# A change to a kernel

A Trainium2 kernel in raw Bass. Each change is traced through the code before it is run; then its result is given, and at the end why.

## The inputs

From the reference program:

~~~python
D_MODEL = 1024
BATCH = 1
SEQ = 256
DEPTH = 2
N_Q_HEADS = 8
N_KV_HEADS = 2
HEAD_DIM = 128
Q_GROUP = N_Q_HEADS // N_KV_HEADS
ATTN_WIDTH = N_Q_HEADS * HEAD_DIM
KV_WIDTH = N_KV_HEADS * HEAD_DIM
ROPE_AXIS_DIM = HEAD_DIM // 2
ROPE_THETA = 10000.0
GRID_W = 64
Q_BLOCK = 128
LRU_WIDTH = D_MODEL
LRU_BLOCKS = 8
LRU_BLOCK_W = LRU_WIDTH // LRU_BLOCKS
CONV_WIDTH = 4
CONV_PAD_LEFT = 2
CONV_PAD_RIGHT = 1
LRU_C = 8.0
N_BRANCHES = 2
IN_WIDTH = ATTN_WIDTH + 2 * KV_WIDTH + 2 * LRU_WIDTH + N_BRANCHES * D_MODEL
D_FF = 2816
N_EXPERTS = 8
TOP_K = 2
EXPERT_FF = 3584
N_DENSE = (DEPTH + 1) // 2
N_MOE = DEPTH // 2
N_MOD = 6
NORM_EPS = 1e-6
MEM_LEN = 256
MLA_HEADS = 6
MLA_NOPE = 64
MLA_ROPE = 32
MLA_V = 64
MLA_Q_RANK = 256
MLA_KV_RANK = 128
DIFF_HEADS = 6
DIFF_HD = 32
MOBA_HEADS = 4
MOBA_HD = 64
MOBA_BLOCK = 256
MOBA_TOPK = 3
MOBA_Q_CHUNK = 32
CROSS_HEADS = 4
CROSS_HD = D_MODEL // CROSS_HEADS
D_FF_2 = 4 * D_MODEL
EPS = 1e-6
NEG = -1e30
C_Q = MLA_Q_RANK
def setup_inputs(seed=0):
    out = dict(first_inputs(seed))
    for name, value in second_inputs(seed + 1).items():
        if name != "x":
            out[name + "_2"] = value
    return out
def setup_inputs(seed=0):
    import zlib
    import numpy as np
    out = dict(_drawn_inputs(seed))
    spreads = {}
    factors = {'q_norm_gain': 7.28,
     'k_norm_gain': 8.0,
     'lru_b_a': 8.0,
     'lru_b_x': 7.102,
     'router_b': 5.774,
     'attn_norm_2': 3.421,
     'mla_q_norm_2': 8.0,
     'mla_kv_norm_2': 8.0,
     'diff_lambda_q1_2': 3.888,
     'diff_lambda_k1_2': 8.0,
     'diff_sub_norm_2': 5.497,
     'cross_norm_2': 8.0,
     'mem_norm_2': 8.0,
     'final_norm_2': 2.878}
    for name, (base, spread) in spreads.items():
        noise = np.random.default_rng([zlib.crc32(name.encode()), seed]).standard_normal(out[name].shape)
        drawn = base * np.exp(spread * noise) if base else spread * noise
        out[name] = __import__('jax').numpy.asarray(drawn.astype(out[name].dtype))
    for name, factor in factors.items():
        out[name] = (out[name] * factor).astype(out[name].dtype)
    return out
~~~

## The kernel

This version passes the check below. Parts that the changes do not touch are left out, as marked.

~~~python
from contextlib import ExitStack
import math
import numpy as np
import concourse.bass as bass
from concourse import mybir
F32 = mybir.dt.float32
F32R = mybir.dt.float32r
I32 = mybir.dt.int32
ACT = mybir.ActivationFunctionType
ALU = mybir.AluOpType
X = mybir.AxisListType.X
P = 128
T = 256
TT = T // P
D = 1024
# ... lines 16 to 24 left out
FF, EXPERTS, EFF = 2816, 8, 3584
FT, EFT = FF // P, EFF // P
TOP_K = 2
EXTRA = TOP_K * T // (P + 1)
TURNS = EXPERTS + EXTRA
MLA_H, NOPE, ROPE, MLA_V, QR, KVR = 6, 64, 32, 64, 256, 128
QKD = NOPE + ROPE
DIFF_H, DIFF_HD = 6, 32
# ... lines 33 to 39 left out
A_END = QR + KVR + ROPE
# ... lines 41 to 44 left out
RING_A, RING_B, RING_MIX = 5, 7, 4
GROUPS = EFF // 512
TURN_AT = 4
HI_BUFFERS = 6
# ... lines 49 to 79 left out
N_2, O2_0, CQ_0, CO_0 = len(PIECES_2), 10, 14, 18
# ... lines 81 to 97 left out
    (name, c), half = MIX_ITEMS[n // 2], n % 2
# ... lines 99 to 111 left out
def expert_slots():
# ... lines 113 to 117 left out
    return order + [("down", GROUPS - 1)]
def expert_events():
    events, pieces = [], [(what, g, half) for what, g in expert_slots() for half in range(2)]
    for p, (what, g, half) in enumerate(pieces):
# ... lines 122 to 129 stand in the diff
            events.append(("turn", GROUPS - 1))
# ... lines 131 to 136 stand in the diff
    return [("ck", l, j) for j in range(4)] + [("cv", l, 0, t) for t in range(TT)]
# ... lines 138 to 144 left out
class Tiles:
    def __init__(self):
        self.value, self.who, self.nth, self.bank, self.rotation = {}, {}, {}, {}, []
# ... lines 148 to 228 left out
            self.add(memory_steps(l)[0], "acc")
# ... lines 230 to 266 left out
    def hidden(self, name, at, n):
        for j in range(n + LAG):
            if j < n:
                self.add((name, *at, j), "act" if name == "mlp" else "dve")
            if j >= LAG:
                if j - LAG == n - 1:
                    for i in range(2 * TT - 1):
                        self.add((name + "_down_part", *at, i), "acc")
                self.add((name + "_down", *at, j - LAG), "acc")
# ... lines 276 to 298 stand in the diff
    def attention(self, units, l, b):
# ... lines 300 to 308 left out
                self.add(memory_steps(l)[fill_at(s)], "acc")
# ... lines 310 to 313 left out
    def add(self, key, who):
        self.value[key] = len(self.value) + 1
        self.who[key] = who
        if who != "acc":
            self.bank[key] = len(self.rotation)
            self.rotation.append(key)
            self.count[who] += 1
            self.nth[key] = self.count[who]
# ... lines 322 to 390 left out
        self.first_half, self.slot, self.ready, self.before = [], [], [], []
# ... lines 392 to 394 left out
        for n, key in enumerate(self.items):
# ... lines 396 to 418 left out
        self.at = {key: n for n, key in enumerate(self.items)}
# ... lines 420 to 425 left out
        for half in range(2):
            self.add((name, l, c, half), mix_done_key(l, MIX_AT[name, c] + half))
    def add(self, key, last_read):
        self.items.append(key)
        self.last_read.append(last_read)
# ... lines 431 to 434 left out
    grid_w, theta, half = 64, 10000.0, HD // 4
# ... lines 436 to 442 left out
    half = ROPE // 2
    f = np.float32
    return np.power(f(10000.0), -np.arange(half, dtype=f) / f(half)).astype(f).reshape(1, half)
def program(nc, I, out):
    plan, stream = Tiles(), Stream()
    with ExitStack() as ctx:
        sems = {}
        def sem(name):
            if name not in sems:
                sems[name] = ctx.enter_context(nc.semaphore(name))
            return sems[name]
# ... lines 454 to 547 left out
        hidden_split_moe = rounded("hidden_split_moe", free_at, 2, 512)
# ... lines 549 to 562 left out
        y_hi, y_lo = rounded("y_hi", y_hi_at, 512), rounded("y_lo", y_at, 2, 512)
# ... lines 564 to 566 left out
        weights_hi = rounded("weights_hi", hi_at, HI_BUFFERS, 2048)
# ... lines 568 to 570 left out
        xg_hi, xg_lo = rounded("xg_hi", TT * D, KD, P), rounded("xg_lo", TT * D + KD * P, KD, P)
        xg = Region(TT * D + KD * P, KD * P).cut(KD, P)
        before_me, all_ones = (Region(y_at + i * P, P).cut(P) for i in range(2))
        gain_row = Region(TT * D, D).cut(D)
# ... lines 575 to 612 left out
        ob = two.cut(TT, DIFF_H, 2 * DIFF_HD)
        latent_junk = Region(pipe_at, 4096).cut(TT, DW)
        osq = Region(cross_at, TT * A_END).cut(TT, DIFF_H, 2 * DIFF_HD)
# ... lines 616 to 671 left out
        value = plan.value
        ready = [sem(f"slot{h // 2}_{h % 2}_landed") for h in range(2 * RING_B)]
        pe_done = sem("pe_done")
        emptied = {"act": sem("act_emptied"), "dve": sem("dve_emptied")}
        acc_emptied = sem("acc_emptied")
        def slot_mem(s):
            return ring_mem[:, s, :] if s < RING_A else late_slots[s - RING_A]
        def rest_mem(s):
            return ring_rest[:, s, :] if s < RING_A else late_rest[:, s - RING_A, :]
        def bank(key):
            return ps[:, 4 + plan.bank[key] % 4, :]
        def acc(t, c):
            return ps[:, 2 * t + c, :]
# ... lines 685 to 763 left out
        def extra_turn(eng, table, e, top):
# ... lines 765 to 771 stand in the diff
                    turn(e)
# ... lines 773 to 787 stand in the diff
            what, g, half = moe_pieces[p]
            return stream.at["moe", what, 0, g]
        def piece_cols(mem, p):
            what, g, half = moe_pieces[p]
            return mem[:, half * 2048:(half + 1) * 2048]
        def piece_done(p, e):
            name, g = piece_key(*moe_pieces[p % n_pieces])
            return (value[name, 0, g] - (turn_steps if p < 0 else 0)) + e * turn_steps
# ... lines 796 to 817 left out
        def piece(l, n):
# ... lines 819 to 838 left out
        def _(sp):
            for t in range(TT):
                sp.dma_start(x[:, t], I["x"][0, t * P:(t + 1) * P, :]).then_inc(sem(f"x_landed_{t}"), 16)
            def load(n):
                if stream.items[n][0] == "hold":
                    return
                if stream.before[n]:
                    sp.wait_ge(pe_done, max(value[stream.last_read[b]] for b in stream.before[n]))
                for dst, src in source(stream.items[n]):
                    sp.dma_start(dst, src).then_inc(ready[stream.first_half[n]], 16)
            for n in range(stream.before_experts):
                load(n)
            per_turn = 3 * GROUPS
            slot_per_turn = 16 * per_turn // RING_B
            def load_turn(turn, expert, first):
                for i in range(per_turn):
                    n = stream.before_experts + i
                    s = stream.slot[n]
                    if not first:
                        before = stream.last_read[stream.before[n + per_turn][-1]]
                        sp.wait_ge(pe_done, (value[before] - turn_steps) + turn * turn_steps)
                    elif stream.before[n]:
                        sp.wait_ge(pe_done, max(value[stream.last_read[b]] for b in stream.before[n]))
                    else:
                        sp.wait_ge(sem("lru_dir_done"), 2 * L)
                        sp.wait_ge(sem("xn_ready"), 3 * 2 * L)
                    what, g = expert_slots()[i]
                    dst, src = expert_source(what, expert, g, slot_mem(s))
                    sp.dma_start(dst, src).then_inc(ready[2 * s], 16)
            def skip_turn(e):
                for n in range(stream.before_experts + per_turn - RING_B, stream.before_experts + per_turn):
                    s = stream.slot[n]
                    sp.wait_ge(ready[2 * s], (stream.ready[n] - slot_per_turn) + e * slot_per_turn)
                    sp.sem_inc(ready[2 * s], slot_per_turn)
            load_turn(0, 0, True)
            with sp.Fori(1, EXPERTS) as e:
                load_turn(e, e, False)
            with sp.Fori(EXPERTS, TURNS) as e:
                with sp.If(extra_turn(sp, more, e, 1) > 0):
# ... lines 878 to 883 stand in the diff
                sp.wait_ge(sem("out_ready"), t + 1)
                sp.dma_start(out[0, t * P:(t + 1) * P, :], x[:, t]).then_inc(sem("out_stored"), 16)
            sp.wait_ge(sem("out_stored"), 16 * TT)
        @block.gpsimd
        def _(pool):
            chain = [0]
            def link(ins):
                chain[0] += 1
                ins.then_inc(sem("pool_chain"), 1)
                pool.wait_ge(sem("pool_chain"), chain[0])
            def load(dst, src, name):
                pool.dma_start(dst, src).then_inc(sem(name), 16)
            def wide(row):
                return row.rearrange("(o n) -> o n", o=1).partition_broadcast(P)
# ... lines 898 to 919 left out
            pool.wait_ge(sem("route_constants"), 2)
# ... lines 921 to 928 stand in the diff
            for t in range(TT):
                load(posq_i[:, t:t + 1], I["positions_2"][:, t * P:(t + 1) * P].rearrange("o p -> p o"),
                     "setup2_landed")
            load(inv_freq, I["inv_freq"].partition_broadcast(P), "setup2_landed")
# ... lines 933 to 949 left out
        def _(pe):
            freed_seen = {}
            def open_bank(key):
                n = plan.bank[key]
                if n >= 4:
                    before = plan.rotation[n - 4]
                    who, nth = plan.who[before], plan.nth[before]
# ... lines 957 to 975 left out
            def turn(name, l, src, sem_name, before):
# ... lines 977 to 998 left out
            def project_T(name, l, key, act, tiles, first=0, n=512, ready=None):
                w = wcols(key, n)
                for j in range(tiles):
                    b = open_bank((name, l, first + j))
                    for i in range(2):
                        mm = mm_T(b[:, i * T:(i + 1) * T], w, (2 * j + i) * P, act,
                                  ready=ready if j == i == 0 else None)
# ... lines 1006 to 1245 left out
            for l in range(L):
# ... lines 1247 to 1303 left out
                def down(w, act, m, first, last):
# ... lines 1305 to 1363 left out
            pe.matmul(b[:, 2 * EXPERTS:3 * EXPERTS], all_ones, chosen[:, 0], start=True, stop=False)
            done(pe.matmul(b[:, 2 * EXPERTS:3 * EXPERTS], all_ones, chosen[:, 1], start=False, stop=True))
            base_acc = acc_uses[0]
            def open_at(key_of, e):
# ... lines 1368 to 1374 stand in the diff
                done(pe.matmul(b, hot, y_lo[:, c], start=False, stop=True))
            def gather(open_tile):
                for half in range(2):
                    b = open_tile(half)
                    for i in range(4):
                        k = 4 * half + i
                        for t in range(TT):
# ... lines 1382 to 1388 stand in the diff
                        pe.wait_ge(sem("xg_split_ready"), (p + 1) + e * 2)
                    hi = weights_hi[:, p % HI_BUFFERS].rearrange("p (k n) -> p k n", k=KD // 2)
                    lo = piece_cols(rest_mem(stream.slot[piece_slot(p)]), p).rearrange("p (k n) -> p k n", k=KD // 2)
                    half = moe_pieces[p][2]
                    for i in range(KD // 2):
                        k = half * KD // 2 + i
                        pe.matmul(b, xg_hi[:, k, :], hi[:, i, :], start=(k == 0), stop=False)
                        pe.matmul(b, xg_hi[:, k, :], lo[:, i, :], start=False, stop=False)
                        mm = pe.matmul(b, xg_lo[:, k, :], hi[:, i, :], start=False, stop=(k == KD - 1))
# ... lines 1398 to 1411 stand in the diff
                        at = (2 * half + m) * P
                        for q, (w, sx) in enumerate([(hi, 0), (lo, 0), (hi, 1)]):
                            for c in range(2):
                                mm = pe.matmul(acc(0, c), hidden_split_moe[:, sx, at:at + P],
                                               w[:, m, c * 512:(c + 1) * 512],
# ... lines 1417 to 1423 stand in the diff
                            down(p, g)
# ... lines 1425 to 1428 left out
                    elif kind == "scatter":
                        c = at[0]
                        if c == 0:
                            pe.wait_ge(sem("to_tokens_hot_ready"), 1 + e)
# ... lines 1433 to 1444 stand in the diff
                    else:
                        pe.wait_ge(sem("weighted_ready"), 1 + e)
# ... lines 1447 to 1460 stand in the diff
            for i in range(2 * TT):
                if i < 2:
                    pe.wait_ge(sem("y_split_ready"), 2 * TURNS + i + 1)
                scatter(open_bank(("last_scatter", i)), i // 2, i % 2, last_y_hi[:, i % 2])
            pe.wait_ge(acc_emptied, base_acc + 1 + TURNS)
# ... lines 1466 to 1614 left out
        def _(act):
            chain = [0]
            taken = [0]
            def link(ins):
                chain[0] += 1
                ins.then_inc(sem("act_chain"), 1)
                act.wait_ge(sem("act_chain"), chain[0])
# ... lines 1622 to 1625 left out
            def f(o, i, func, **kw):
                return act.activation(o, i, func, **kw)
# ... lines 1628 to 1662 left out
            def round_2(l, n):
                at, raw, rest, hi = piece_2(l, n)
                act.wait_ge(ready[stream.first_half[at]], stream.ready[at])
                act.wait_ge(pe_done, value[last_in_buffer_2(l, n)])
                f(hi, raw, ACT.Copy).then_inc(sem("rounded_2"), 1)
# ... lines 1668 to 1685 left out
            def attention(units, b, l, scale, beside=None):
                n = len(units)
                probs = probs1 if b == 1 else probs2
                for s in range(n + 3):
                    if beside and 2 <= s < 2 + KD:
                        beside(s - 2)
                    if s < n:
                        for half in range(2 if units[s][0] == "diff" else 1):
# ... lines 1694 to 1696 left out
                            if before in plan.probs_of and plan.probs_of[before][0:2] == (b, l):
                                act.wait_ge(pe_done, value[("PT", *plan.probs_of[before])])
# ... lines 1699 to 1703 left out
                            if b == 2:
# ... lines 1705 to 1712 stand in the diff
                        round_heads(2, l, u, a, a + (2 if a == 6 else 1), "heads_rounded")
# ... lines 1714 to 1721 left out
                    if b == 2 and 0 <= s - 2 < n and s < n:
# ... lines 1723 to 1725 left out
                        if u >= 2:
                            act.wait_ge(pe_done, value["O", b, l, u - 2])
                        empty(f(probsT2[k % 2], src, ACT.Copy), ("PT", b, l, u))
            def load(dst, src, name):
                act.dma_start(dst, src).then_inc(sem(name), 16)
# ... lines 1731 to 1766 left out
            for l in range(L):
                if l:
                    deviation_of_sum(xn, BY_TILE)
                def round_piece(n):
                    at, raw, rest, hi = mix_piece(l, n)
                    act.wait_ge(ready[stream.first_half[at]], stream.ready[at])
                    if n >= HI_MIX:
                        act.wait_ge(pe_done, value[mix_done_key(l, n - HI_MIX)])
                    f(hi, raw, ACT.Copy).then_inc(sem("mix_rounded"), 1)
# ... lines 1776 to 1947 left out
                else:
# ... lines 1949 to 1960 left out
                    for n, (kind, j) in enumerate(steps_ffn):
                        if n + 2 < len(steps_ffn):
                            round_weights(n + 2)
                        if kind == "in":
                            b = full(act, ("ffn", j))
                            if j >= 4:
                                act.wait_ge(emptied["dve"], plan.nth["ffn", j - 4])
# ... lines 1968 to 1974 left out
            scale, shift = modc[:, 1, 3 * KD:4 * KD], modc[:, 1, 2 * KD:3 * KD]
# ... lines 1976 to 2008 stand in the diff
                            act.wait_ge(pe_done, step_at(lambda i: ("moe_gate", i, g), e))
# ... lines 2010 to 2051 stand in the diff
            for t in range(TT):
# ... lines 2053 to 2195 left out
        def _(dve):
            chain = [0]
            taken = [0]
            def link(ins):
                chain[0] += 1
                ins.then_inc(sem("dve_chain"), 1)
                dve.wait_ge(sem("dve_chain"), chain[0])
# ... lines 2203 to 2206 left out
            def tt(o, a, b, op):
                return dve.tensor_tensor(o, a, b, op)
# ... lines 2209 to 2235 left out
            def add_branch(order, step, gate, tmp, before_last, after):
                base = parts_added[0]
                parts_added[0] += len(order)
                for i, (t, c) in enumerate(order):
# ... lines 2240 to 2242 left out
                    xs, added = x[:, t, c * 512:(c + 1) * 512], acc(t, c)
# ... lines 2244 to 2252 left out
            def add_and_norm(order, step, gate, tmp, dst, name):
                first, last = (lambda: norm_tile(0, x, dst, name)), (lambda: norm_tile(1, x, dst, name))
# ... lines 2255 to 2258 left out
            def attention(units, b, l):
                n = len(units)
                probs = probs1 if b == 1 else probs2
                for s in range(n + 3):
# ... lines 2263 to 2307 left out
                    if 0 <= s - 2 < n and (b != 2 or s >= n):
                        u = s - 2
                        src = full(dve, ("PT", b, l, u))
                        if u >= 2:
                            dve.wait_ge(pe_done, value["O", b, l, u - 2])
                        dst = (probsT1 if b == 1 else probsT2)[plan.unit[b, l, u] % 2]
                        empty(dve.tensor_copy(dst, src), ("PT", b, l, u))
                    if 0 <= s - 3 < n:
# ... lines 2316 to 2324 left out
                        else:
                            a = 64 * (h % 2)
# ... lines 2327 to 2334 stand in the diff
                        rest_of_heads(l, "heads", 6 * l + nth + 1, a, a + (1 if nth else 2))
                    if b == 3 and 0 <= s - 4 < n - 1:
                        u = s - 4
# ... lines 2338 to 2344 stand in the diff
                        dve.wait_ge(sem("diff_deviation"), l + 1)
# ... lines 2346 to 2351 left out
            def rest_2(l, n):
                at, raw, rest, hi = piece_2(l, n)
                dve.wait_ge(sem("rounded_2"), N_2 * l + n + 1)
                tt(rest, raw, hi.bitcast(F32), ALU.subtract).then_inc(sem("rest_ready_2"), 1)
            def rest_turned(name, l, nth, gains, hi, lo):
                for j in range(4):
                    b = bank((name, l, j))
                    dve.wait_ge(sem("turned_rounded"), KD // 2 * nth + j + 1)
# ... lines 2360 to 2408 left out
            for l in range(L):
# ... lines 2410 to 2413 left out
                def rest_of_piece(n):
                    at, raw, rest, hi = mix_piece(l, n)
                    dve.wait_ge(sem("mix_rounded"), MIX_PIECES * l + n + 1)
                    tt(rest, raw, hi.bitcast(F32), ALU.subtract).then_inc(sem("mix_rest_ready"), 1)
# ... lines 2418 to 2578 left out
                def rest_of_hidden(j):
                    dve.wait_ge(sem("ffn_hidden_rounded"), j + 1)
                    tt(hidden_split_ffn[:, 1, j % 4], hg[:, j % 4], hidden_split_ffn[:, 0, j % 4].bitcast(F32),
                       ALU.subtract).then_inc(sem("ffn_hidden_split_ready"), 1)
# ... lines 2583 to 2685 left out
                ins.then_inc(sem("to_slots_ready"), 1)
# ... lines 2687 to 2689 left out
            def gated_y(before):
                dve.wait_ge(pe_done, before)
                for c in range(2):
                    stt(y_slots[:, c * 512:(c + 1) * 512], acc(0, c), slot_weight,
                        gb[:, 1, c * 512:(c + 1) * 512], ALU.mult, ALU.mult).then_inc(sem("y_gated"), 1)
# ... lines 2695 to 2698 left out
            def rest_of_tokens(b, gathered, e):
                def rest(half):
                    dve.wait_ge(sem("xg_rounded"), (half + 1) + e * 2)
                    tt(xg_lo[:, 4 * half:4 * half + 4, :], xg[:, 4 * half:4 * half + 4],
                       xg_hi[:, 4 * half:4 * half + 4, :].bitcast(F32), ALU.subtract).then_inc(sem("xg_split_ready"), 1)
                dve.wait_ge(pe_done, gathered)
                for i in range(4):
                    k = 4 + i
                    ins = ts(xg[:, k], b[:, i * P:(i + 1) * P], scale[:, k:k + 1], ALU.mult,
                             shift[:, k:k + 1], ALU.add)
# ... lines 2709 to 2737 stand in the diff
                            dve.wait_ge(pe_done, step_at(lambda i: ("moe_up", i, g), e))
                            dve.wait_ge(emptied["act"], nth_at(lambda i: ("moe_gate", i, g), e))
                            tt(hidden_moe, silu_moe, bank(("moe_up", 0, g)), ALU.mult).then_inc(emptied["dve"], 1)
                            if g == TURN_AT - 2:
                                dve.wait_ge(sem("to_slots_ready"), 1 + e)
                                for t in range(TT):
                                    ins = ts(weighted[:, t], to_slots[:, t], comb[:, t, bass.ds(e, 1)], ALU.mult)
# ... lines 2745 to 2767 stand in the diff
                for name in ("y_gated", "y_split_ready"):
                    dve.wait_ge(sem(name), e * 2)
# ... lines 2770 to 2781 stand in the diff
            dve.sem_inc(acc_emptied, 1)
            for t in range(TT):
                for c in range(2):
                    b = full(dve, ("last_scatter", 2 * t + c))
                    xs = x[:, t, c * 512:(c + 1) * 512]
                    empty(tt(xs, xs, b, ALU.add), ("last_scatter", 2 * t + c))
                dve.wait_ge(emptied["dve"], taken[0])
                dve.wait_ge(sem("final_gain_landed"), 16)
                tt(gained[:, t], x[:, t], gain_row, ALU.mult).then_inc(sem("x_gained"), 1)
# ... lines 2791 to 2940 left out
                def rest_of_hidden(j):
                    dve.wait_ge(sem("hidden_rounded"), n2 * l + j + 1)
                    tt(hidden_split[:, 1, j % 4], squared[:, j % 2], hidden_split[:, 0, j % 4].bitcast(F32),
                       ALU.subtract).then_inc(sem("hidden_split_ready"), 1)
# ... lines 2945 to 2995 left out
~~~

## The check

Each version is built for the chip and then run in the instruction-level simulator with its race detector on. The run must end, and the outputs must be finite and agree with the reference within bounds. A version can fail by a data race, a semaphore race, a deadlock, NaN or inf, wrong values, a read of memory that it has not written, or a refusal by the build. The simulator fills memory that was never written with NaN and refuses most reads of bytes that still belong to an earlier tile. The race detector takes semaphore waits and drains, with what follows from them, as order. Queue order serves between TensorE's matmuls and transposes, except in the row-tile case below; on another engine it does not order a compute instruction's write after an earlier compute instruction's read, whatever the distance. It also counts as data races, when nothing orders them, two engines on one PSUM bank and 32-partition quadrant, reads included; two matmuls from different row tiles of one tiling mode into one bank and quadrant; and two Pool instructions in which different Q7 cores both read or both write the same 16 partitions, the cores being counted from each operand's start partition. A wait on an engine's compute instruction covers its earlier compute instructions. Most reads of SBUF or PSUM bytes last written under another tensor's name are refused, padding included.

## Change 1, to the kernel above

~~~diff
--- before.py
+++ after.py
@@ -122,8 +122,6 @@
         events.append(("piece", p, what, g, half))
         if what == "up" and half and g < 2:
             events.append(("scatter", g))
-        if (what, g, half) == ("up", GROUPS - 1, 1):
-            events.append(("gather",))
         if (what, half) == ("gate", 1) and g:
             events.append(("turn", g - 1))
         if (what, g, half) == ("down", GROUPS - 2, 0):
@@ -131,6 +129,10 @@
         if (what, g, half) == ("down", TURN_AT - 1, 1):
             events.append(("back",))
     return events
+def head_and_tail():
+    events = expert_events()
+    cut = events.index(("piece", 3 * 2 * GROUPS - 5, "up", GROUPS - 1, 1)) + 1
+    return events[:cut], events[cut:]
 def piece_key(what, g, half):
     return ("moe_" + what if half else "moe_" + what + "_first", g)
 def memory_steps(l):
@@ -276,23 +278,28 @@
     def experts(self):
         self.add(("first_gather", 0), "act")
         self.add(("first_gather", 1), "dve")
+        head, tail = head_and_tail()
         for e in range(TURNS):
-            for kind, *at in expert_events():
-                if kind == "piece":
-                    name, g = piece_key(*at[1:])
-                    self.add((name, e, g), {"moe_gate": "act", "moe_up": "dve"}.get(name, "acc"))
-                elif kind == "scatter":
-                    for t in range(TT):
-                        self.add(("scatter", e, at[0], t), "dve")
-                elif kind == "gather":
-                    self.add(("gather", e, 0), "act")
-                    self.add(("gather", e, 1), "dve")
-                elif kind == "turn":
-                    self.add(("moe_T", e, at[0]), "acc")
-                else:
-                    self.add(("back", e), "acc")
+            if e:
+                self.add(("gather", e, 0), "act")
+                self.add(("gather", e, 1), "dve")
+                self.expert_part(tail, e - 1)
+            self.expert_part(head, e)
+        self.expert_part(tail, TURNS - 1)
         for i in range(2 * TT):
             self.add(("last_scatter", i), "dve")
+    def expert_part(self, events, e):
+        for kind, *at in events:
+            if kind == "piece":
+                name, g = piece_key(*at[1:])
+                self.add((name, e, g), {"moe_gate": "act", "moe_up": "dve"}.get(name, "acc"))
+            elif kind == "scatter":
+                for t in range(TT):
+                    self.add(("scatter", e, at[0], t), "dve")
+            elif kind == "turn":
+                self.add(("moe_T", e, at[0]), "acc")
+            else:
+                self.add(("back", e), "acc")
     def transposes(self, name, l):
         for j in range(4):
             self.add((name, l, j), "dve" if j % 2 or name in ("tr3", "tr4", "tr5") else "act")
@@ -765,7 +772,7 @@
             eng.wait_ge(sem("extra_turns_known"), 1)
             return eng.value_load(table[0:1, bass.ds(e - EXPERTS, 1)], min_val=0, max_val=top)
         def over_turns(eng, turn, skipped):
-            with eng.Fori(0, EXPERTS) as e:
+            with eng.Fori(1, EXPERTS) as e:
                 turn(e)
             with eng.Fori(EXPERTS, TURNS) as e:
                 with eng.If(extra_turn(eng, more, e, 1) > 0):
@@ -773,15 +780,18 @@
                 with eng.Else():
                     skipped(e)
         turn_steps = value["moe_gate", 1, 0] - value["moe_gate", 0, 0]
-        turn_empties = {who: plan.nth["gather", 1, i] - plan.nth["gather", 0, i]
-                        for i, who in enumerate(("act", "dve"))}
-        def nth_at(key_of, e):
-            key = key_of(0)
-            return plan.nth[key] + e * turn_empties[plan.who[key]]
-        def step_at(key_of, e):
-            return value[key_of(0)] + e * turn_steps
-        moe_events = expert_events()
-        moe_pieces = [at[1:] for kind, *at in moe_events if kind == "piece"]
+        turn_empties = {who: plan.nth[name, 1, 0] - plan.nth[name, 0, 0]
+                        for who, name in (("act", "moe_gate"), ("dve", "moe_up"))}
+        def nth_at(key_of, e, back=0):
+            key = key_of(1)
+            n = turn_empties[plan.who[key]]
+            return (plan.nth[key] - (1 + back) * n) + e * n
+        def step_at(key_of, e, back=0):
+            return (value[key_of(1)] - (1 + back) * turn_steps) + e * turn_steps
+        def of_turn_at(first, per_turn, e, back=0):
+            return (first - back * per_turn) + e * per_turn
+        moe_head, moe_tail = head_and_tail()
+        moe_pieces = [at[1:] for kind, *at in moe_head + moe_tail if kind == "piece"]
         n_pieces = len(moe_pieces)
         per_slot = 3 * GROUPS // RING_B
         def piece_slot(p):
@@ -878,6 +888,9 @@
                     load_turn(e, extra_turn(sp, expert_of, e, EXPERTS - 1), False)
                 with sp.Else():
                     skip_turn(e)
+            sp.wait_ge(pe_done, value["moe_down", TURNS - 1, GROUPS - 1])
+            sp.dma_start(gain_row, I["final_gain"].rearrange("(o n) -> o n", o=1).partition_broadcast(P))\
+                .then_inc(sem("final_gain_landed"), 16)
             for n in range(stream.before_experts + TURNS * per_turn, len(stream.items)):
                 load(n)
             for t in range(TT):
@@ -921,8 +934,6 @@
             pool.affine_select(out=before_me, in_=all_ones, compare_op=ALU.is_gt, fill=0.0, base=0,
                                pattern=[[1, P]], channel_multiplier=-1).then_inc(sem("route_constants"), 1)
             pool.wait_ge(pe_done, value["moe_down", TURNS - 1, GROUPS - 1])
-            pool.wait_ge(sem("xg_split_ready"), 2 + 2 * TURNS)
-            load(gain_row, wide(I["final_gain"]), "final_gain_landed")
             load(mem_nat, I["mem_2"][0].rearrange("(t p) d -> p t d", p=P), "mem_landed")
             pool.wait_ge(emptied["dve"], plan.nth["last_scatter", 2 * TT - 1])
             load(posk_i, I["positions_2"].partition_broadcast(P), "setup2_landed")
@@ -1368,7 +1379,7 @@
                 before = plan.rotation[plan.bank[key_of(1)] - 4]
                 who = plan.who[before]
                 pe.wait_ge(emptied[who], (plan.nth[before] - turn_empties[who]) + e * turn_empties[who])
-                return bank(key_of(0))
+                return bank(key_of(1))
             def scatter(b, t, c, y_part):
                 hot = to_tokens_hot[:, t * P:(t + 1) * P]
                 pe.matmul(b, hot, y_part, start=True, stop=False)
@@ -1382,7 +1393,7 @@
                             mm = pe.matmul(b[:, i * P:(i + 1) * P], xn_moe[:, t, k * P:(k + 1) * P],
                                            to_slots[:, t], start=(t == 0), stop=(t == 1))
                     done(mm)
-            def expert_turn(e):
+            def expert_part(events, e, back=0):
                 def project(b, p, g):
                     pe.wait_ge(sem("moe_rest_ready"), (p + 1) + e * n_pieces)
                     if p < 2:
@@ -1398,14 +1409,14 @@
                     done(mm)
                 def down(p, g):
                     half = moe_pieces[p][2]
-                    pe.wait_ge(sem("moe_rest_ready"), (p + 1) + e * n_pieces)
+                    pe.wait_ge(sem("moe_rest_ready"), of_turn_at(p + 1, n_pieces, e, back))
                     if g == 0 and half == 0:
                         pe.wait_ge(acc_emptied, base_acc + 1 + e)
                     if g < GROUPS - 1:
                         if half == 0:
-                            pe.wait_ge(sem("hidden_moe_ready"), (g + 1) + e * (GROUPS + 1))
+                            pe.wait_ge(sem("hidden_moe_ready"), of_turn_at(g + 1, GROUPS + 1, e, back))
                     else:
-                        pe.wait_ge(sem("hidden_moe_ready"), (g + 1 + half) + e * (GROUPS + 1))
+                        pe.wait_ge(sem("hidden_moe_ready"), of_turn_at(g + 1 + half, GROUPS + 1, e, back))
                     hi = weights_hi[:, p % HI_BUFFERS].rearrange("p (m n) -> p m n", m=2)
                     lo = piece_cols(rest_mem(stream.slot[piece_slot(p)]), p).rearrange("p (m n) -> p m n", m=2)
                     for m in range(2):
@@ -1417,7 +1428,7 @@
                                                start=(g == 0 and half == 0 and m == 0 and q == 0),
                                                stop=(g == GROUPS - 1 and half == 1 and m == 1 and q == 2))
                     done(mm)
-                for kind, *at in moe_events:
+                for kind, *at in events:
                     if kind == "piece":
                         p, what, g, half = at
                         if what == "down":
@@ -1433,12 +1444,9 @@
                         pe.wait_ge(sem("y_split_ready"), (c + 1) + e * 2)
                         for t in range(TT):
                             scatter(open_at(lambda i: ("scatter", i, c, t), e), t, c, y_hi[:, :])
-                    elif kind == "gather":
-                        pe.wait_ge(sem("to_slots_ready"), 2 + e)
-                        gather(lambda half: open_at(lambda i: ("gather", i, half), e))
                     elif kind == "turn":
                         g = at[0]
-                        pe.wait_ge(emptied["dve"], nth_at(lambda i: ("moe_up", i, g), e))
+                        pe.wait_ge(emptied["dve"], nth_at(lambda i: ("moe_up", i, g), e, back))
                         for m in range(4):
                             mm = pe.transpose(acc(1, 1)[:, m * P:(m + 1) * P], hidden_moe[:, m * P:(m + 1) * P], ident)
                         done(mm)
@@ -1447,14 +1455,21 @@
                         for t in range(TT):
                             mm = pe.transpose(acc(1, 0)[:, t * P:(t + 1) * P], weighted[:, t], ident)
                         done(mm)
+            def expert_turn(e):
+                pe.wait_ge(sem("to_slots_ready"), 1 + e)
+                gather(lambda half: open_at(lambda i: ("gather", i, half), e))
+                expert_part(moe_tail, e, 1)
+                expert_part(moe_head, e)
             def skipped(e):
-                pe.wait_ge(pe_done, (value["moe_down", 0, GROUPS - 1] - turn_steps) + e * turn_steps)
+                pe.wait_ge(pe_done, (value["moe_up", 0, GROUPS - 1] - turn_steps) + e * turn_steps)
                 pe.sem_inc(pe_done, turn_steps)
             pe.wait_ge(sem("to_slots_ready"), 1)
             gather(lambda half: open_bank(("first_gather", half)))
             for j in range(4):
                 wait_emptied(pe, plan.rotation[plan.bank["first_gather", 0] + 1 - j])
+            expert_part(moe_head, 0)
             over_turns(pe, expert_turn, skipped)
+            expert_part(moe_tail, TURNS, 1)
             freed_seen["dve"] = plan.nth["moe_up", TURNS - 1, 0]
             freed_seen["act"] = plan.nth["moe_gate", TURNS - 1, 0]
             pe.wait_ge(sem("to_tokens_hot_ready"), 1 + TURNS)
@@ -1705,8 +1720,8 @@
                                 ins.then_inc(sem("exp_done"), 1)
                             else:
                                 empty(ins, ("S", b, l, s, half))
-                    if b == 2 and s in (5, 8):
-                        round_2(l, O2_0 + s // 8)
+                    if b == 2 and s in (4, 6):
+                        round_2(l, O2_0 + s // 6)
                     if b == 2 and s - 3 in (DIFF_H + MOBA_H, DIFF_H + MOBA_H + 2, DIFF_H + MOBA_H + 4):
                         u = s - 4
                         a = 6 if u < DIFF_H + MOBA_H else (u - DIFF_H - MOBA_H) // 2
@@ -1976,33 +1991,33 @@
             def round_y(c, dst, e):
                 act.wait_ge(sem("y_gated"), (c + 1) + e * 2)
                 f(dst, y_slots[:, c * 512:(c + 1) * 512], ACT.Copy).then_inc(sem("y_rounded"), 1)
-            def round_tokens(b, gathered, evicted, second_evicted):
+            def evict_tokens(b, gathered):
                 act.wait_ge(pe_done, gathered)
                 for k in range(4):
                     ins = f(xg[:, k], b[:, k * P:(k + 1) * P], ACT.Identity,
                             scale=scale[:, k:k + 1], bias=shift[:, k:k + 1])
                 ins.then_inc(emptied["act"], 1)
-                for half in range(2):
-                    if half:
-                        act.wait_ge(emptied["dve"], second_evicted)
-                    else:
-                        act.wait_ge(emptied["act"], evicted)
-                    f(xg_hi[:, 4 * half:4 * half + 4, :], xg[:, 4 * half:4 * half + 4], ACT.Copy)\
-                        .then_inc(sem("xg_rounded"), 1)
-            def expert_turn(e):
-                def round_piece(p):
-                    n = piece_slot(p)
-                    s = stream.slot[n]
-                    if moe_pieces[p][2] == 0:
-                        act.wait_ge(ready[2 * s], stream.ready[n] + e * (16 * per_slot))
-                    act.wait_ge(pe_done, piece_done(p - HI_BUFFERS, e))
-                    f(weights_hi[:, p % HI_BUFFERS], piece_cols(slot_mem(s), p), ACT.Copy)\
-                        .then_inc(sem("moe_rounded"), 1)
-                for p in range(5):
-                    round_piece(p)
-                round_y(0, y_hi[:, :], e)
-                round_piece(5)
-                for kind, *at in moe_events:
+            def round_tokens(half):
+                f(xg_hi[:, 4 * half:4 * half + 4, :], xg[:, 4 * half:4 * half + 4], ACT.Copy)\
+                    .then_inc(sem("xg_rounded"), 1)
+            def round_weights_of(p, e):
+                n = piece_slot(p)
+                s = stream.slot[n]
+                if moe_pieces[p][2] == 0:
+                    act.wait_ge(ready[2 * s], stream.ready[n] + e * (16 * per_slot))
+                act.wait_ge(pe_done, piece_done(p - HI_BUFFERS, e))
+                f(weights_hi[:, p % HI_BUFFERS], piece_cols(slot_mem(s), p), ACT.Copy)\
+                    .then_inc(sem("moe_rounded"), 1)
+            def round_last_hidden(e, half):
+                if half == 0:
+                    act.wait_ge(pe_done, step_at(lambda i: ("moe_T", i, GROUPS - 1), e, 1))
+                else:
+                    act.wait_ge(pe_done, step_at(lambda i: ("moe_down", i, GROUPS - 2), e, 1))
+                    act.wait_ge(sem("hidden_moe_ready"), of_turn_at(GROUPS, GROUPS + 1, e, 1))
+                f(hidden_split_moe[:, 0, half * 256:half * 256 + 256], acc(1, 1)[:, half * 256:half * 256 + 256],
+                  ACT.Copy).then_inc(sem("hidden_moe_rounded"), 1)
+            def expert_head(e):
+                for kind, *at in moe_head:
                     if kind == "piece":
                         p, what, g, half = at
                         if (what, half) == ("gate", 1):
@@ -2010,42 +2025,61 @@
                             if g:
                                 act.wait_ge(emptied["dve"], nth_at(lambda i: ("moe_up", i, g - 1), e))
                             f(silu_moe, bank(("moe_gate", 0, g)), ACT.Silu).then_inc(emptied["act"], 1)
-                        if (what, g, half) == ("down", GROUPS - 2, 1):
-                            act.wait_ge(pe_done, step_at(lambda i: ("moe_down", i, g), e))
-                            act.wait_ge(sem("hidden_moe_ready"), GROUPS + e * (GROUPS + 1))
-                            f(hidden_split_moe[:, 0, 256:512], acc(1, 1)[:, 256:512], ACT.Copy)\
-                                .then_inc(sem("hidden_moe_rounded"), 1)
                         if p + HI_BUFFERS < n_pieces:
-                            round_piece(p + HI_BUFFERS)
+                            round_weights_of(p + HI_BUFFERS, e)
                     elif kind == "scatter":
                         if at[0] == 0:
                             act.wait_ge(pe_done, step_at(lambda i: ("scatter", i, 0, TT - 1), e))
                             round_y(1, y_hi[:, :], e)
-                    elif kind == "gather":
-                        round_tokens(bank(("gather", 0, 0)), step_at(lambda i: ("gather", i, 0), e),
-                                     nth_at(lambda i: ("gather", i, 0), e), nth_at(lambda i: ("gather", i, 1), e))
                     elif kind == "turn":
-                        n = 512 if at[0] < GROUPS - 1 else 256
                         act.wait_ge(pe_done, step_at(lambda i: ("moe_T", i, at[0]), e))
-                        f(hidden_split_moe[:, 0, 0:n], acc(1, 1)[:, 0:n], ACT.Copy)\
-                            .then_inc(sem("hidden_moe_rounded"), 1)
+                        f(hidden_split_moe[:, 0, :], acc(1, 1), ACT.Copy).then_inc(sem("hidden_moe_rounded"), 1)
                     else:
                         act.wait_ge(pe_done, step_at(lambda i: ("back", i), e))
                         f(to_tokens, acc(1, 0)[:, 0:T], ACT.Copy, accum_out=slot_weight)\
                             .then_inc(sem("to_tokens_ready"), 1)
+            def expert_turn(e):
+                round_weights_of(0, e)
+                evict_tokens(bank(("gather", 1, 0)), step_at(lambda i: ("gather", i, 0), e))
+                act.wait_ge(emptied["act"], nth_at(lambda i: ("gather", i, 0), e))
+                round_tokens(0)
+                round_weights_of(1, e)
+                act.wait_ge(emptied["dve"], nth_at(lambda i: ("gather", i, 1), e))
+                round_tokens(1)
+                round_last_hidden(e, 0)
+                round_weights_of(2, e)
+                round_last_hidden(e, 1)
+                for p in range(3, HI_BUFFERS):
+                    round_weights_of(p, e)
+                round_y(0, y_hi[:, :], e)
+                expert_head(e)
             def skipped(e):
                 n = turn_empties["act"]
-                act.wait_ge(emptied["act"], (plan.nth["gather", 0, 0] - n) + e * n)
+                act.wait_ge(emptied["act"], (plan.nth["moe_gate", 0, GROUPS - 1] - n) + e * n)
                 act.sem_inc(emptied["act"], n)
                 act.wait_ge(sem("to_tokens_ready"), 1 + e)
                 act.sem_inc(sem("to_tokens_ready"), 1)
                 act.wait_ge(sem("y_rounded"), e * 2)
                 act.sem_inc(sem("y_rounded"), 2)
+                act.wait_ge(sem("moe_rounded"), e * n_pieces)
+                act.sem_inc(sem("moe_rounded"), n_pieces)
+                act.wait_ge(sem("hidden_moe_rounded"), e * (GROUPS + 1) - 2)
+                act.sem_inc(sem("hidden_moe_rounded"), GROUPS + 1)
             taken[0] += 1
-            round_tokens(bank(("first_gather", 0)), value["first_gather", 0], plan.nth["first_gather", 0],
-                         plan.nth["first_gather", 1])
+            evict_tokens(bank(("first_gather", 0)), value["first_gather", 0])
+            act.wait_ge(emptied["act"], plan.nth["first_gather", 0])
+            round_tokens(0)
+            act.wait_ge(emptied["dve"], plan.nth["first_gather", 1])
+            round_tokens(1)
+            for p in range(5):
+                round_weights_of(p, 0)
+            round_y(0, y_hi[:, :], 0)
+            round_weights_of(5, 0)
+            expert_head(0)
             over_turns(act, expert_turn, skipped)
-            taken[0] += TURNS * turn_empties["act"]
+            for half in range(2):
+                round_last_hidden(TURNS, half)
+            taken[0] += TURNS * turn_empties["act"] - 1
             for c in range(2):
                 round_y(c, last_y_hi[:, c], TURNS)
             f(st[:, 2 * TT + 2:2 * TT + 3], eps, ACT.Sqrt)
@@ -2327,8 +2361,8 @@
                             tile = h // 2 + (0 if kind == "mla" else 6)
                             ins = dve.tensor_copy(oT[a:a + 64, tile], o[a:a + 64, 0:T])
                         empty(ins, ("O", b, l, u))
-                    if b == 2 and s in (6, 9):
-                        rest_2(l, O2_0 + s // 9)
+                    if b == 2 and s in (5, 7):
+                        rest_2(l, O2_0 + s // 7)
                     if b == 2 and s - 3 in (DIFF_H + MOBA_H, DIFF_H + MOBA_H + 2, DIFF_H + MOBA_H + 4):
                         nth = (s - 3 - DIFF_H - MOBA_H) // 2
                         a = nth - 1 if nth else 6
@@ -2338,7 +2372,9 @@
                         rest_of_heads(l, "cross", CROSS_H * l + u + 1, 2 * u, 2 * u + 2)
                     if b == 2 and s == DIFF_H + 3:
                         dve.wait_ge(emptied["dve"], taken[0])
-                        link(tt(osq, ob, ob, ALU.mult))
+                        tt(osq, ob, ob, ALU.mult).then_inc(sem("diff_squares"), 1)
+                    if b == 2 and s == DIFF_H + 5:
+                        dve.wait_ge(sem("diff_squares"), l + 1)
                         dve.tensor_reduce(small[:, 0:12].rearrange("p (t h) -> p t h", t=TT), osq, X, ALU.add)\
                             .then_inc(sem("diff_sums"), 1)
                     if b == 2 and s == n:
@@ -2709,29 +2745,20 @@
                 ins.then_inc(emptied["dve"], 1)
                 rest(0)
                 rest(1)
-            def expert_turn(e):
-                def rest_of_piece(p):
-                    s = stream.slot[piece_slot(p)]
-                    dve.wait_ge(sem("moe_rounded"), (p + 1) + e * n_pieces)
-                    tt(piece_cols(rest_mem(s), p), piece_cols(slot_mem(s), p),
-                       weights_hi[:, p % HI_BUFFERS].bitcast(F32), ALU.subtract).then_inc(sem("moe_rest_ready"), 1)
-                def rest_of_hidden(nth, a, z):
-                    dve.wait_ge(sem("hidden_moe_rounded"), nth + e * (GROUPS + 1))
-                    tt(hidden_split_moe[:, 1, a:z], acc(1, 1)[:, a:z], hidden_split_moe[:, 0, a:z].bitcast(F32),
-                       ALU.subtract).then_inc(sem("hidden_moe_ready"), 1)
-                def add_scattered(c):
-                    for t in range(TT):
-                        dve.wait_ge(pe_done, step_at(lambda n: ("scatter", n, c, t), e))
-                        xs = x[:, t, c * 512:(c + 1) * 512]
-                        tt(xs, xs, bank(("scatter", 0, c, t)), ALU.add).then_inc(emptied["dve"], 1)
-                for p in range(3):
-                    rest_of_piece(p)
-                gated_y(piece_done(-1, e))
-                rest_of_piece(3)
+            def rest_of_weights_of(p, e):
+                s = stream.slot[piece_slot(p)]
+                dve.wait_ge(sem("moe_rounded"), (p + 1) + e * n_pieces)
+                tt(piece_cols(rest_mem(s), p), piece_cols(slot_mem(s), p),
+                   weights_hi[:, p % HI_BUFFERS].bitcast(F32), ALU.subtract).then_inc(sem("moe_rest_ready"), 1)
+            def rest_of_hidden(nth, a, z, e, back=0):
+                dve.wait_ge(sem("hidden_moe_rounded"), of_turn_at(nth, GROUPS + 1, e, back))
+                tt(hidden_split_moe[:, 1, a:z], acc(1, 1)[:, a:z], hidden_split_moe[:, 0, a:z].bitcast(F32),
+                   ALU.subtract).then_inc(sem("hidden_moe_ready"), 1)
+            def first_half_of_y(e):
                 rest_of_y(0, y_hi[:, :], e)
                 dve.sem_inc(acc_emptied, 1)
-                rest_of_piece(4)
-                for kind, *at in moe_events:
+            def expert_head(e):
+                for kind, *at in moe_head:
                     if kind == "piece":
                         p, what, g, half = at
                         if (what, half) == ("up", 1):
@@ -2745,23 +2772,35 @@
                                 ins.then_inc(sem("weighted_ready"), 1)
                                 dve.wait_ge(sem("weighted_ready"), 1 + e)
                                 find_slots(e + 1)
-                        if (what, g, half) == ("down", GROUPS - 2, 1):
-                            rest_of_hidden(GROUPS + 1, 256, 512)
                         if p + HI_BUFFERS - 1 < n_pieces:
-                            rest_of_piece(p + HI_BUFFERS - 1)
+                            rest_of_weights_of(p + HI_BUFFERS - 1, e)
                         if (what, g, half) == ("gate", 1, 0):
                             rest_of_y(1, y_hi[:, :], e)
                     elif kind == "scatter":
-                        add_scattered(at[0])
-                    elif kind == "gather":
-                        rest_of_tokens(bank(("gather", 0, 1)), step_at(lambda i: ("gather", i, 1), e), e + 1)
+                        c = at[0]
+                        for t in range(TT):
+                            dve.wait_ge(pe_done, step_at(lambda n: ("scatter", n, c, t), e))
+                            xs = x[:, t, c * 512:(c + 1) * 512]
+                            tt(xs, xs, bank(("scatter", 0, c, t)), ALU.add).then_inc(emptied["dve"], 1)
                     elif kind == "turn":
-                        rest_of_hidden(at[0] + 1, 0, 512 if at[0] < GROUPS - 1 else 256)
+                        rest_of_hidden(at[0] + 1, 0, 512, e)
                     else:
                         tokens_hot(e + 1)
+            def expert_turn(e):
+                rest_of_weights_of(0, e)
+                rest_of_tokens(bank(("gather", 1, 1)), step_at(lambda i: ("gather", i, 1), e), e)
+                rest_of_hidden(GROUPS, 0, 256, e, 1)
+                rest_of_weights_of(1, e)
+                rest_of_hidden(GROUPS + 1, 256, 512, e, 1)
+                for p in range(2, 4):
+                    rest_of_weights_of(p, e)
+                gated_y(step_at(lambda i: ("moe_down", i, GROUPS - 1), e, 1))
+                rest_of_weights_of(4, e)
+                first_half_of_y(e)
+                expert_head(e)
             def skipped(e):
                 n = turn_empties["dve"]
-                dve.wait_ge(emptied["dve"], (plan.nth["gather", 0, 1] - n) + e * n)
+                dve.wait_ge(emptied["dve"], (plan.nth["moe_up", 0, GROUPS - 1] - n) + e * n)
                 dve.sem_inc(emptied["dve"], n)
                 dve.wait_ge(acc_emptied, L + 1 + e)
                 dve.sem_inc(acc_emptied, 1)
@@ -2770,12 +2809,22 @@
                     dve.sem_inc(sem(name), 2)
                 dve.wait_ge(sem("to_tokens_hot_ready"), 1 + e)
                 dve.sem_inc(sem("to_tokens_hot_ready"), 1)
-                dve.wait_ge(sem("xg_split_ready"), 2 + e * 2)
-                dve.sem_inc(sem("xg_split_ready"), 2)
+                dve.wait_ge(sem("moe_rest_ready"), e * n_pieces)
+                dve.sem_inc(sem("moe_rest_ready"), n_pieces)
+                dve.wait_ge(sem("hidden_moe_ready"), e * (GROUPS + 1) - 2)
+                dve.sem_inc(sem("hidden_moe_ready"), GROUPS + 1)
             taken[0] += 1
             rest_of_tokens(bank(("first_gather", 1)), value["first_gather", 1], 0)
+            for p in range(4):
+                rest_of_weights_of(p, 0)
+            gated_y(step_at(lambda i: ("moe_down", i, GROUPS - 1), 0, 1))
+            rest_of_weights_of(4, 0)
+            first_half_of_y(0)
+            expert_head(0)
             over_turns(dve, expert_turn, skipped)
-            taken[0] += TURNS * turn_empties["dve"]
+            rest_of_hidden(GROUPS, 0, 256, TURNS, 1)
+            rest_of_hidden(GROUPS + 1, 256, 512, TURNS, 1)
+            taken[0] += TURNS * turn_empties["dve"] - 1
             gated_y(value["moe_down", TURNS - 1, GROUPS - 1])
             for c in range(2):
                 rest_of_y(c, last_y_hi[:, c], TURNS)
~~~

### Trace

1. Inventory.
- `expert_events` loses "gather". `head_and_tail` cuts after piece 37.
- `Tiles.experts` adds first_gather, head 0, then per turn gather e, tail e-1, head e, and a final tail.
- `over_turns` starts at 1. `nth_at` and `step_at` gain `back`, and `of_turn_at` is added.
- The gain_row DMA moves from Pool to SP, and Pool loses an `xg_split_ready` wait.
- PE: `open_at` returns `bank(key_of(1))`, `expert_part` is added, and `skipped` waits on moe_up.
- Act: rounding is split into functions, and `skipped` gains moe_rounded and hidden_moe_rounded.
- DVE: the same split, and `skipped` swaps xg_split_ready for moe_rest_ready and hidden_moe_ready.
- Attention b=2: round_2/rest_2 go from s=5,8/6,9 to s=4,6/5,7. The reduce of osq moves from s=9 to s=11 behind `diff_squares`.

2. The cut. GROUPS = 7 gives 42 pieces, and 3*2*7-5 = 37. The slot order ends with down 6, and the index names (37, up, 6, 1), so the last pieces are 38, 39 = down 5 and 40, 41 = down 6. The tail is piece 38, turn 6, pieces 39, 40, 41. Scatters (g < 2) and "back" (down 3) are in the head. If the tuple were absent, `index` would raise. The old gather stood at ("up", 6, 1), and pairs 19 and 20 must be down 5 and 6 for turn 6 to come after up 6. This is consistent.

3. Step numbers. The old order was head e, gather, tail e. The new order is head e, gather e+1, tail e. Each value of turn 0 is therefore unchanged, and old ("gather",0) is now ("gather",1). Only the last gather is gone. `piece_done(-1, 0)` = value[moe_down,0,6] - turn_steps = value[first_gather,1], as `step_at(...,0,1)` also gives.

4. Banks. Rotation per turn is 7 gate + 7 up + 4 scatter + 2 gather = 20, a multiple of 4, so `bank(key_of(1))` is right for every e. For gather(1,h) the entry 4 earlier belongs to turn 0. Does `(nth - n) + e*n` still hold? At e=1 it gives that turn 0 eviction itself, which is the right one. Head 0 asks for counts one turn lower, and the `wait_emptied` loop over four rotation entries covers its first banks.

5. Eviction counts. Act: 8 per turn. DVE: 7+4+1 = 12. The act total is 1 + 11*7 + 10 = 88, and `taken` gets 1 + 88 - 1. DVE: 1 + 11*11 + 10 = 132 = 1 + 132 - 1. Both agree. After the loops open_bank for last_scatter waits on turn 10's gate/up counts, which skips also supply.

6. Turn e=1 on three queues.
- PE waits to_slots_ready 2, which find_slots(1) in head 0 gives, then gathers.
- Act rounds piece 0 (moe_up_first 6 done), evicts gather, rounds half 0, rounds piece 1, waits for DVE's half, rounds half 1, then waits moe_T(0,6).
- PE gets there through piece 38, which needs moe_rest_ready 39+42-42 = 39 and hidden_moe_ready 6. Both come from head 0.
- DVE does rest 0 (moe_rounded 43), tokens, hidden 7, rest 1, hidden 8.
- Act's second hidden half waits for piece 39 and hidden_moe_ready 7. DVE reaches 7 without needing anything later from act.
- Act's piece 4 buffer waits for piece 40 and piece 5's for 41. PE 41 needs hidden_moe_ready 8, which follows act's second half. No cycle.

7. Can SP block pieces 0..5? Items 0..2 reuse the slots of items 14..16, all read in the head. Items 5 and 6 reuse down 5 and 6, whose readers do not need items 5 and 6. Closed.

8. xg, xg_hi, xg_lo. Act and DVE overwrite them after pe_done reaches gather(e). PE had then finished head e-1, whose pieces 0 and 1 waited xg_split_ready 1+2(e-1) and 2+2(e-1), so DVE's earlier reads of xg and xg_hi are ordered too, including DVE's own read-before-write. `rest_of_tokens(..., e)` expects xg_rounded 2e+1 and 2e+2. Act gives 2 up front and 2 per turn, which matches.

9. hidden_split_moe and acc(1,1). T6 overwrites acc(1,1) after PE waited hidden_moe_ready 6 for piece 38. Act writes columns 0:256 after T6, while piece 39 reads 256:512. Columns 256:512 wait for piece 39. Act's second read of acc(1,1) waits `of_turn_at(GROUPS, ...)`, DVE's first read, so the two never share the bank. The next transposition into it follows PE's wait for the eighth.

10. silu_moe at g=0 has no DVE wait of its own. Act's earlier wait for the gather eviction on DVE covers moe_up(e-1,6). In head 0 the wait for first_gather 1 stands.

11. Skips, e = 8..10. After head e-1, pe_done is value[moe_up,e-1,6], exactly the skip's wait. hidden_moe_rounded has 8(e-1)+6 = 8e-2, also the wait. moe_rounded and moe_rest_ready have 42e, because the head rounds through 35+6 = 41 and rests through 36+5 = 41. After three skips both hidden counts are 86. The final piece 38 wants 6-8+88 = 86 and hidden 7 wants 87, which act's first half gives. Buffers and slots still hold pieces 38..41, since SP loads nothing in a skip. A run of a turn after a skipped one would break this. `more` is filled in unseen lines, but the old skip likewise kept one pending y. xg_split_ready and xg_rounded are not read after a skip.

12. y. gated_y waits moe_down(e-1,6), and slot_weight is rewritten only at "back" of head e. acc_emptied is raised before down 0, which waits base+1+e. The last gated_y follows the final tail on DVE.

13. gain_row starts at TT*D and covers exactly xg_hi. SP waits for pe_done of the last moe_down, after all PE reads; DVE's reads are ordered by PE's xg_split_ready waits. The last gather no longer exists, so Pool's dropped wait guarded nothing. SP's later loads do not feed the experts, so its new wait makes no cycle. A plain broadcast F32 load is legal on HWDGE. `final_gain_landed` still reaches 16 once.

14. Python e=0 and negative constants. `bass.ds(0, 1)` is a static index. Sums such as -2 + e*8 start at e=1, giving 6. `e - EXPERTS` already carries a negative constant.

15. Attention. s//6 for 4, 6 is 0, 1, and s//7 for 5, 7 is 0, 1; piece order holds and rests follow roundings. Might round_2 at s=4 wait for a matmul that comes later? `last_in_buffer_2` and the slot plan are left out, so this stays open.

16. osq lives from s=9 to s=11. The reduce waits `diff_squares` at l+1, raised by the tt, so the read after write is ordered. Whether cross_at is written between, and at which s act waits diff_sums, stands in omitted lines. The visible consumer, diff_deviation, is waited for at s == n. The tests reach s-3 = 14, and MLA's six units after ten make n 16, well after 11. No printed line breaks it.

17. Weighing. No printed line yields a fault. The riskiest new access is the deferred tail of a last real turn before skips, closed by the 8e-2 and 42e waits of `skipped`. Remaining doubt lies in the earlier round_2 and later reduce, against unseen waits. The forecast is that the version passes.

Verdict before the run: it passes the check (chance of passing: 77 in 100).

### Result

The version deadlocked.

~~~text
DeadlockException: Deadlock detected!
simulate(): machine quiescent with 36 timeline(s) still parked — deadlock:
  core 0 I-15766: parked on SemWait { wait: SyncWait { sync_type: semaphore, id: 114, ant_name: Some("pe_done"), wait_mode: sem_ge_imm, wait_value: Some(909), wait_reg: None }, receive_overhead_ns: 8 }
  core 0 I-19149: parked on SemWait { wait: SyncWait { sync_type: semaphore, id: 205, ant_name: Some("hidden_moe_rounded"), wait_mode: sem_ge_imm, wait_value: Some(87), wait_reg: None }, receive_overhead_ns: 7 }
  core 0 I-754: parked on SemWait { wait: SyncWait { sync_type: semaphore, id: 114, ant_name: Some("pe_done"), wait_mode: sem_ge_imm, wait_value: Some(910), wait_reg: None }, receive_overhead_ns: 0 }
  core 0 I-8431: parked on SemWait { wait: SyncWait { sync_type: semaphore, id: 160, ant_name: Some("hidden_moe_ready"), wait_mode: sem_ge_imm, wait_value: Some(87), wait_reg: None }, receive_overhead_ns: 29 }
[cut]
~~~

## Trying a fix

DVE is parked on `hidden_moe_rounded` 87, which is 7 - 8 + 88: `rest_of_hidden(GROUPS, 0, 256, TURNS, 1)`. PE's `hidden_moe_ready` 87 is piece 40 of the last tail. The message is cut and names no engines; likely 909 is Act and 910 the wait for the last `moe_down`.

A tail of turns 0 to 9 follows the next turn's two gather steps; `expert_part(tail, TURNS - 1)` follows its head directly. `step_at` extrapolates turn 1, so for `TURNS` with `back` 1 it gives two too many. With the last step 910, `moe_T` is 907, yet `round_last_hidden(TURNS, 0)` asks for 909, piece 40 itself. The second half would ask for 910 instead of 908.

Act needs the planned values there. Other final waits use plan values, head counts or per-turn counts.

~~~diff
--- before.py
+++ after.py
@@ -2009,9 +2009,7 @@
                 f(weights_hi[:, p % HI_BUFFERS], piece_cols(slot_mem(s), p), ACT.Copy)\
                     .then_inc(sem("moe_rounded"), 1)
-            def round_last_hidden(e, half):
-                if half == 0:
-                    act.wait_ge(pe_done, step_at(lambda i: ("moe_T", i, GROUPS - 1), e, 1))
-                else:
-                    act.wait_ge(pe_done, step_at(lambda i: ("moe_down", i, GROUPS - 2), e, 1))
+            def round_last_hidden(e, half, step):
+                act.wait_ge(pe_done, step)
+                if half:
                     act.wait_ge(sem("hidden_moe_ready"), of_turn_at(GROUPS, GROUPS + 1, e, 1))
                 f(hidden_split_moe[:, 0, half * 256:half * 256 + 256], acc(1, 1)[:, half * 256:half * 256 + 256],
@@ -2047,7 +2045,7 @@
                 act.wait_ge(emptied["dve"], nth_at(lambda i: ("gather", i, 1), e))
                 round_tokens(1)
-                round_last_hidden(e, 0)
+                round_last_hidden(e, 0, step_at(lambda i: ("moe_T", i, GROUPS - 1), e, 1))
                 round_weights_of(2, e)
-                round_last_hidden(e, 1)
+                round_last_hidden(e, 1, step_at(lambda i: ("moe_down", i, GROUPS - 2), e, 1))
                 for p in range(3, HI_BUFFERS):
                     round_weights_of(p, e)
@@ -2078,6 +2076,6 @@
             expert_head(0)
             over_turns(act, expert_turn, skipped)
-            for half in range(2):
-                round_last_hidden(TURNS, half)
+            for half, key in enumerate([("moe_T", TURNS - 1, GROUPS - 1), ("moe_down", TURNS - 1, GROUPS - 2)]):
+                round_last_hidden(TURNS, half, value[key])
             taken[0] += TURNS * turn_empties["act"] - 1
             for c in range(2):
~~~

Act now waits for 907 and 908, which PE reaches with the last transposition and piece 39, before it needs `hidden_moe_ready` 87 and 88. Inside the loop the waits are unchanged. Each wait still covers PE's reads of the columns being overwritten, and no semaphore count moves. What remains is code that the deadlock hid: the earlier `round_2`, the later reduce of `osq` and the moved `gain_row` load, whose surroundings are partly left out. A pass is more likely than not. Chance of passing: 77 in 100.

The patched version passed the check.

The run confirms the cause: with only Act's two final `pe_done` waits moved to plan values, the deadlock is gone and the check passes. The patched version was not run on a chip. The patch cures the fault and gives up no part of the change; the loop's waits stay as they were. The pass also covers the earlier `round_2` and the later `osq` reduce, on whose left-out surroundings the forecast could only reserve judgment.

## Why change 1 failed

The deciding rule is the code's own arithmetic: a wait for at least a count is met only if that many increments can happen without work that the waiter does after the wait. Extrapolating a step by `turn_steps` holds only while exactly that many steps lie between it and the same step of the next turn. Before the change each turn, turn 10 included, held its own gather, so the pattern was exact. The same program would hang a chip, since the cycle of waits is in the program itself (chip not run).

The trace in hindsight. Step 3 noted "Only the last gather is gone" and did not carry it into `step_at`. Step 11 then closed the final tail with "hidden 7 wants 87, which act's first half gives", without evaluating that half's own wait; the claim is false, since that half never gets past its wait. The printed formula, `(value[key_of(1)] - (1 + back) * turn_steps) + e * turn_steps` at e = 11 and back = 1, gives `value["moe_T", 1, 6] + 9 * turn_steps`, which could have been set against the plan.

Step 6 traced the tail at e=1, where a gather precedes it, and no later step traced the last tail's own `pe_done` waits. Step 5 did count the missing gather for the eviction totals, 88 and 132, and those are right; the same subtraction was not made for `pe_done`. Step 17 named the deferred tail as the riskiest access but closed it with the 8e-2 and 42e waits of `skipped`, which say nothing of `pe_done`. Its sentence "No printed line yields a fault" is false: the printed `experts` and `step_at` together yield this one. The earlier `round_2` and the later reduce, where it put the remaining doubt, passed in the patched version.

To carry over. When a turn is rotated so that its tail runs after the next turn's start, evaluate every extrapolated wait of the peeled last tail against the plan's real values, and check each semaphore separately for steps that the last turn no longer has.
